# A change to a kernel

A Trainium2 kernel in raw Bass. Each change is traced through the code before it is run; then its result is given, and at the end why.

## The inputs

From the reference program:

~~~python
D_MODEL = 1024
BATCH = 1
SEQ = 256
DEPTH = 1
DEC_BATCH = 8
DEC_SEQ = 1
PAST_LEN = 256
PAGE_SIZE = 128
H_A = 4
DK_A = 128
DV_A = 128
W_A = H_A * DV_A
HGRN_CHUNK = 64
H_B = 4
DK_B = 64
DV_B = 2 * DK_B
QK_B = H_B * 2 * DK_B
W_B = H_B * DV_B
Q_BLOCK = 128
NEG_INF = -1e30
N_EXPERTS = 32
TOP_K = 4
D_FF = D_MODEL
SWIGLU_LIMIT = 7.0
SWIGLU_ALPHA = 1.702
MOE_BLOCK = 128
EPS = 1e-6
IN_SPLITS = (W_A, 2 * W_A, 3 * W_A, 4 * W_A, 4 * W_A + QK_B, 4 * W_A + 2 * QK_B,
             4 * W_A + 2 * QK_B + W_B, 4 * W_A + 2 * QK_B + W_B + D_MODEL)
D_IN = 4 * W_A + 2 * QK_B + W_B + 2 * D_MODEL
kernel_name = 'hgrn2_diffattn_moe_decoder_step'
~~~

The reference program's inputs, by name, type and shape:

~~~text
x_prompt: float32 [1, 256, 1024]
x_sample: float32 [8, 1, 1024]
cache_k: float32 [1, 20, 128, 4, 128]
cache_v: float32 [1, 20, 128, 4, 128]
state_hgrn: float32 [1, 8, 4, 128, 128]
page_table: int32 [8, 2]
c_prompt: float32 [1, 1024]
c_sample: float32 [8, 1024]
w_mod: float32 [1, 1024, 6144]
b_mod: float32 [1, 6144]
g_pre_mix: float32 [1, 1024]
g_post_mix: float32 [1, 1024]
g_pre_ffn: float32 [1, 1024]
g_post_ffn: float32 [1, 1024]
w_in: float32 [1, 1024, 5632]
hgrn_lb: float32 [2, 512]
g_hgrn: float32 [1, 4, 128]
lam_q1: float32 [1, 64]
lam_k1: float32 [1, 64]
lam_q2: float32 [1, 64]
lam_k2: float32 [1, 64]
g_subln: float32 [1, 128]
w_proj_a: float32 [1, 512, 1024]
w_proj_b: float32 [1, 512, 1024]
w_out: float32 [1, 1024, 1024]
w_router: float32 [1, 1024, 32]
b_router: float32 [1, 32]
w_gate_up: float32 [1, 32, 1024, 2048]
b_gate_up: float32 [1, 32, 2048]
w_down: float32 [1, 32, 1024, 1024]
b_down: float32 [1, 32, 1024]
~~~

## The kernel

This version passes the check below. Parts that the changes do not touch are left out, as marked.

~~~python
import math
from contextlib import ExitStack
import numpy as np
import concourse.bass as bass
from concourse import mybir
F32 = mybir.dt.float32
BF16 = mybir.dt.bfloat16
I32 = mybir.dt.int32
U32 = mybir.dt.uint32
ALU = mybir.AluOpType
ACT = mybir.ActivationFunctionType
AX = mybir.AxisListType.X
P = 128
D = 1024
KC = D // P
TP = 256
NS = 8
T = TP + NS
NCH = 3
# ... lines 20 to 27 left out
E = 32
TOPK = 4
M = 32
MAXB = E + T * TOPK // M + 1
# ... lines 32 to 37 left out
SLOT = 2048
# ... lines 39 to 44 left out
CONST_WIDTHS = [("ident", 128), ("onehot_e", E), ("ones", 128), ("tri", 128), ("iota_slot", M), ("iota_e", E),
                ("steps", 9), ("slot", 1), ("causal", 128), ("bias", H * 384), ("scan", T),
                ("sbias", PAST + 1), ("pair", 32), ("selt", NS), ("maps", 2), ("lamc", 2), ("valid", 2)]
CONST = {}
_at = 0
for _n, _w in CONST_WIDTHS:
    CONST[_n] = (_at, _w)
    _at += _w
NCONST = _at
def constants():
    c = np.zeros((P, NCONST), np.float32)
    def put(name, a):
        at, w = CONST[name]
        c[: a.shape[0], at:at + w] = a
    p = np.arange(P)
    put("ident", np.eye(P))
    put("ones", np.ones((P, P)))
    put("tri", (p[:, None] < p[None, :]).astype(np.float32))
    put("iota_slot", np.tile(np.arange(M), (P, 1)))
    put("iota_e", np.tile(np.arange(E), (P, 1)))
    put("causal", ((p[:, None] // CHUNK == p[None, :] // CHUNK) & (p[:, None] <= p[None, :])))
    slopes = 2.0 ** (-8.0 * np.arange(1, H + 1) / H)
    bias = np.zeros((P, H, 384))
# ... lines 68 to 103 left out
AUX_ORDER = ["vt"] + [f"xt{k}" for k in range(KC)] + """
# ... lines 105 to 108 left out
AUX_ORDER += "lp sm0 lc sm1 xs rt2 xa0 xa1 l0 rt0 xb0 xb1 l1 rt1".split()
CHUNKS = [2, 0, 1]
AUX = {n: i for i, n in enumerate(AUX_ORDER)}
# ... lines 112 to 114 left out
def build(nc, a, o):
    ctx = ExitStack()
    with ctx:
        def sb(name, shape, dt=F32):
            return ctx.enter_context(nc.sbuf_tensor(name, shape, dt))
        sems = {}
        def S(name):
            if name not in sems:
                sems[name] = ctx.enter_context(nc.semaphore(name))
            return sems[name]
        big = sb("big", [P, (NSLOT - 1) * UNIT])
        late = big[:, 0:8 * SLOT]
        ring = big[:, 8 * SLOT:12 * SLOT]
        low = {}
        at = 12 * SLOT
        for n, w in (("x", NCH * D), ("gates", 2 * KC * T), ("agT", H * T), ("va", 2 * W), ("vb", 2 * W), ("vas", W),
                     ("vbs", W), ("lamv", 256), ("cT", KC * 32), ("vrows", P), ("VTs", 72), ("VT", P)):
            low[n] = big[:, at:at + w]
            at += w
        assert at <= 9 * UNIT, at
        x = low["x"].rearrange("p (c d) -> p c d", c=NCH)
# ... lines 136 to 144 left out
        cst = sb("cst", [P, NCONST])
        wide = sb("wide", [P, NCH * D])
        hTG = sb("hTG", [P, KC * T + 2 * D])
        hT = hTG[:, 0:KC * T].rearrange("p (k t) -> p k t", k=KC)
        mod = sb("mod", [P, 3, 512])
        gpost = sb("gpost", [P, 512])
        gpre = sb("gpre", [P, 512])
        G = hTG[:, KC * T:KC * T + 2 * D].rearrange("p (s n) -> p s n", s=2)
        att_even = sb("att", [P, 2, 384])
# ... lines 154 to 160 stand in the diff
                            for i in range(4))
        tab = sb("tab", [1, E + 2], I32)
        used_tab = sb("used_tab", [1, E], I32)
        pgt = sb("pgt", [1, NS * NPG], I32)
        x_spill = nc.dram_tensor("x_spill", (NS, D), F32, kind="Internal").ap()
        q_rows = nc.dram_tensor("q_rows", (NS, W), F32, kind="Internal").ap()
        g_rows = nc.dram_tensor("g_rows", (4, 9, D), F32, kind="Internal").ap()
        PB = [ctx.enter_context(nc.psum_tensor(f"PB{i}", [P, 512], F32)) for i in range(8)]
        def C(name, rows=P):
            at, w = CONST[name]
            return cst[0:rows, at:at + w]
# ... lines 172 to 181 left out
        at = base + 4096 + H * T
        KT_ = late[:, at:at + H * T].rearrange("p (h t) -> p h t", h=H)
# ... lines 184 to 193 left out
        eps = sb("eps", [P, 1])
# ... lines 195 to 198 left out
        xn = wide[:, :].rearrange("p (c d) -> p c d", c=NCH)
# ... lines 200 to 221 left out
        wr = sb("wr", [P, KC, E])
        wrA = C("scan")[:, 0:KC * E].rearrange("p (k e) -> p k e", k=KC)
        br = sb("br", [P, E])
        VC, VG1, VG2, VLB, VGA, VGB, NV = 0, 72, 80, 88, 96, 100, 101
        at += H * T
        assert at + 612 <= 8 * SLOT
        ssm = late[:, at:at + 612]
# ... lines 229 to 237 left out
        at = 0
        for n, w in (("ssq", 3), ("rs", 3), ("lb", 12), ("omlb", 4), ("lam", 8), ("egl", 16), ("nm", 16),
                     ("l", 16), ("r", 16), ("snm", 1), ("sl", 1), ("sr", 1), ("top", 24), ("idx", 24),
                     ("idf", 24), ("ge", 12), ("gs", 3), ("gr", 3), ("g", 12), ("grel", 12),
                     ("nb", 32), ("incl", 32), ("cmp", 32), ("first", NCH), ("y2", 6), ("vaT", 32), ("vbT", 32),
                     ("osa", 32), ("osb", 32), ("gsl", 1), ("coef", 1), ("s2", 6), ("rs2", 3), ("lcon", 2 * E), ("places", NCH * E)):
            sm[n] = (at, w)
            at += w
        assert at <= 672, at
        def sv(n, lo=0, hi=None, rows=P, r0=0):
            s, w = sm[n]
            return small[r0:rows, s + lo:s + (w if hi is None else hi)]
# ... lines 250 to 252 left out
        dead, _w = CONST["bias"]
        mo["lin"], mo["sig"] = (modf[:, 1024 + i * 256:1024 + (i + 1) * 256] for i in range(2))
        mo["y"] = tok[:, :]
        mo["y_part"] = cst[:, CONST["scan"][0] - 64:CONST["scan"][0] + 448]
        mo["eq"] = attf[:, 0:NCH * TOPK * M]
        mo["Pm"] = attf[:, 384:384 + NCH * M]
        mo["PgT"] = attf[:, 480:480 + T]
        b_down = [gpre[:, :], gpost[:, :]]
        gate_T = C("tri")[:, 0:NCH * E]
# ... lines 262 to 268 stand in the diff
        mo["eqG"] = cst[:, dead + 1088:dead + 1472]
        mo["Pg"] = cst[:, dead + 512:dead + 608]
        x1_last = modf[:, 0:D]
        squares = cst[:, dead:dead + 512]
# ... lines 273 to 281 stand in the diff
        def own_rows(tile, j):
            return tile[32 * j + 32 - NS:32 * j + 32, :].rearrange("t (u w) -> t u w", u=4)
        def own_cols_of(rows, j):
            return rows.rearrange("t (u g w) -> t g u w", u=4, g=4)[:, j]
        def x1_of(c):
            return x1_last if c == 1 else wide[:, 2 * D:3 * D]
        x1r = big[:, 3 * UNIT:3 * UNIT + 256]
        g2r = big[:, 4 * UNIT:4 * UNIT + 2 * D].rearrange("p (s d) -> p s d", s=2)
        outr = big[:, 5 * UNIT:5 * UNIT + NCH * D].rearrange("p (c d) -> p c d", c=NCH)
# ... lines 291 to 293 left out
        DN, MISC, ACC2 = (PB[5 + ((AUX["rt1"] + 2) + i) % 3] for i in range(3))
# ... lines 295 to 304 left out
        def aux(name):
            return PB[5 + (AUX[name] + 1) % 3]
        rows_of = [P, P, NS]
        def after_unit(n):
# ... lines 309 to 313 left out
            if u[0] == "in" and u[1] == FIRST:
                return "aux_full", AUX["r4"] + 1
# ... lines 316 to 325 left out
        def _(sp):
# ... lines 327 to 342 left out
            for dst, src in ((vrows[VC:VC + 8, :], a["c_prompt"].rearrange("a (k p) -> (a k) p", p=P)),
                             (vrows[VC + 8:VC + 72, :], a["c_sample"].rearrange("a (k p) -> (a k) p", p=P)),
                             (cst[:, 0:P + E], a["consts"][:, 0:P + E])):
                sp.dma_start(dst, src).then_inc(S("small_loaded"), 16)
            sp.dma_start(x[:, 0:2, :], a["x_prompt"][0].rearrange("(c p) d -> p c d", p=P)).then_inc(S("x_loaded"), 16)
            for n, u in enumerate(UNITS):
# ... lines 349 to 353 left out
                dst = slot(n % 4)
                if u[0] == "mod":
                    src = wmod[:, u[2], u[1] * 2048:(u[1] + 1) * 2048]
                elif u[0] == "sc":
                    src = wmod[:, 2 * u[1]:2 * u[1] + 2, D:2 * D]
                    dst = dst.rearrange("p (k n) -> p k n", k=2)
                elif u[0] == "in":
                    src = win[:, :, u[1] * 512 + u[2] * 256:u[1] * 512 + (u[2] + 1) * 256]
                    dst = dst.rearrange("p (k n) -> p k n", k=KC)
                elif u[0] == "pb":
                    w = a["w_proj_b"][0].rearrange("(h p) n -> p h n", p=P)
                    src = w[:, :, u[1] * 512:(u[1] + 1) * 512]
                    dst = dst.rearrange("p (h n) -> p h n", h=H)
                else:
                    src = a["w_out"][0, u[1] * 256:(u[1] + 1) * 256, :].rearrange("(k p) n -> p k n", p=P)
                    dst = dst.rearrange("p (k n) -> p k n", k=2)
                sp.dma_start(dst, src).then_inc(S(f"piece{n % 4}_landed"), 16)
# ... lines 371 to 393 left out
            sp.wait_ge(S("x_spilled"), 16 * 4)
            sp.wait_ge(S("h2_ready"), 2)
            sp.wait_ge(S("x1_half"), 4)
            sp.wait_ge(S("aux_full"), AUX["l1"] + 1)
            load_unit(9)
            sp.wait_ge(S("tab_ready"), 1)
            for n in range(NSLOT, NLOAD):
                e, u = (n - NSLOT) // NU, (n - NSLOT) % NU
                if n == NSLOT or u == 0:
                    before = sp.value_load(used_tab[0:1, e:e + 1], min_val=0, max_val=NU * MAXB)
# ... lines 404 to 406 left out
                else:
                    src = a["w_down"][0, E - 1, 4 * P:8 * P, :].rearrange("(p r) n -> p (r n)", r=4)
                    for i, (r0, r1) in enumerate(LAST_ROWS):
                        cols = slice(r0 * D, r1 * D)
                        sp.dma_start(unit_slot(n)[:, cols], src[:, cols]).then_inc(S(f"piece{i}_landed"), 16)
            before = sp.value_load(used_tab[0:1, E - 2:E - 1], min_val=0, max_val=NU * MAXB)
            sp.wait_ge(S("w_used"), before + NU)
            sp.dma_start(g2r[:, 0, :], bass.AP(g_rows.tensor, 9 * D, [[0, P], [1, D]])).then_inc(S("g2_loaded"), 16)
            for j in range(4):
                cols = slice(j * 256, (j + 1) * 256)
                sp.dma_start(x1r[32 * j:32 * j + NS, :], x_spill[:, cols]).then_inc(S("x1_back"), 16)
                sp.dma_start(g2r[32 * j:32 * j + NS, 1, 0:256], g_rows[1, 1:9, cols]).then_inc(S("g2_loaded"), 16)
# ... lines 419 to 424 left out
        def _(pool):
# ... lines 426 to 428 left out
            pool.memset(mod[:, 1:3, :], 0.0).then_inc(S("zeroed"), 1)
            pool.wait_ge(S("hT_ready"), KC)
            pool.wait_ge(S("sh1_landed"), 32)
            pool.wait_ge(S("zeroed"), 1)
# ... lines 433 to 442 left out
            for j in range(2):
                src = bass.AP(a["g_pre_ffn"].tensor, j * 512, [[0, 32], [1, 512]])
                pool.dma_start(gpre[32 * j:32 * j + 32, :], src).then_inc(S("gpost_loaded"), 16)
            pool.dma_start(wr[:, :, :], a["w_router"][0].rearrange("(k p) e -> p k e", p=P)).then_inc(S("wr_loaded"), 16)
# ... lines 447 to 450 left out
            def pages(b, dst, cache, sem):
                for g in range(NPG):
                    page = pool.value_load(pgt[0:1, b * NPG + g:b * NPG + g + 1], min_val=0,
                                           max_val=a["cache_k"].shape[1] - 1)
                    src = a[cache][0, bass.ds(page, 1), :, :, :].rearrange("a p h n -> p (a h n)")
                    pool.dma_start(dst[:, b % 2, g, :], src).then_inc(S(f"{sem}{b % 2}_loaded"), 16)
# ... lines 457 to 485 left out
                    pool.dma_start(S0[:, h % 2, :, :], st_in[h + 2]).then_inc(S(f"s0_{h % 2}_loaded"), 16)
            pool.wait_ge(S("mod_free"), 3)
            for which, (g, first) in enumerate(((1, 0), (2, 2), (1, 2), (2, 0))):
                for i in range(2):
                    j = first + i
# ... lines 491 to 505 stand in the diff
            for half in range(2):
                for q in range(2):
                    src = a["w_router"][0].rearrange("(q v j w) e -> v q w j e", q=2, v=2, j=4)[half, q]
                    pool.dma_start(wr_s[64 * half:64 * half + 64, q * P:(q + 1) * P].rearrange("w (j e) -> w j e", j=4),
                                   src).then_inc(S("sffn_loaded"), 16)
            for which, parts in ((3, ffn_scale), (2, ffn_shift)):
# ... lines 512 to 520 stand in the diff
            pool.wait_ge(S("cst_loaded"), 16)
            pool.tensor_copy(sel[:, :], C("onehot_e", 96)).then_inc(S("sel_ready"), 1)
            pool.wait_ge(S("h2_ready"), NCH)
            pool.wait_ge(S("aux_full"), AUX["rt1"] + 1)
            for j in range(4):
                for half in range(2):
                    pool.dma_start(b_down[half][32 * j:32 * j + 32, :], a["b_down"][0, :, half * 512:(half + 1) * 512]
                                   ).then_inc(S("bdown_loaded"), 16)
        @block.tensor
        def _(pe):
            def begin(name):
                if AUX[name] >= 3:
                    pe.wait_ge(S("aux_free"), AUX[name] - 2)
                return aux(name)
            def full(mm):
                mm.then_inc(S("aux_full"), 1)
# ... lines 537 to 542 left out
            def idle_products(n):
                for _ in range(n):
                    pe.matmul(PB[3][:, :], zeros[:, :], biases[:, 0:512], start=True, stop=True)
# ... lines 546 to 549 left out
            def first_bias(bank, kind):
                pe.wait_ge(S("bmod_loaded"), 16)
                for j in range(4):
                    pe.matmul(bank[32 * j:32 * j + 32, 0:256], ident[0:4, j:j + 1].to_broadcast([4, 32]),
                              mod[0:4, 0, kind * 256:(kind + 1) * 256], start=True, stop=False,
                              tile_position=(0, 32 * j))
# ... lines 556 to 718 left out
            def sample_rows(name):
                bank = begin(name)
                pe.wait_ge(S("proj_free" if name == "vas" else "kk_ready"), PROJ["vas"] + 1 if name == "vas" else 1)
                for h in range(H):
                    out = bank[32 * h:32 * h + NS, 0:P]
                    if name == "vas":
                        mm = pe.matmul(out, C("selt"), tok[:, h * P:(h + 1) * P], start=True, stop=True,
                                       tile_position=(0, 32 * h))
# ... lines 727 to 735 left out
            def outer(pair, b):
                banks = [begin(f"ou{2 * pair + i}{b}") for i in range(2)]
                pe.wait_ge(S("aux_free"), AUX["kks"] + 1)
# ... lines 739 to 763 left out
            def out_b(h):
                bank = begin(f"ob{h}")
                pe.wait_ge(S("aux_free"), AUX[f"pt{h}"] + 1)
# ... lines 767 to 815 left out
            def logit_const_parts():
                bank = begin("lp")
                pe.wait_ge(S("wr_loaded"), 32)
                pe.wait_ge(S("aux_free"), AUX["mt1"] + 1)
# ... lines 820 to 864 left out
            def branch(name, src, first):
                for s in range(KC):
                    if first + s == 2:
# ... lines 868 to 873 left out
                    i = first + s
# ... lines 875 to 902 left out
            def group_sum(name, sums, step):
                bank = begin(name)
                pe.wait_ge(S("samples_act"), step)
                for j in range(4):
                    mm = pe.matmul(bank[32 * j:32 * j + 32, 0:1], C("onehot_e"), sums, start=True, stop=True)
# ... lines 908 to 914 left out
            def sample_logits():
# ... lines 916 to 918 left out
                for q in range(2):
                    for j in range(4):
                        at = (4 * q + j) * E
                        mm = pe.matmul(bank[0:32, 0:E], h2sT[:, q * P + 32 * j:q * P + 32 * j + 32], wr_s[:, at:at + E],
                                       start=(at == 0), stop=(at == 7 * E))
# ... lines 924 to 940 left out
            def logits(c):
                bank = begin(f"rt{c}")
                pe.wait_ge(S(f"x1T{c}_copied"), 3)
                full(pe.matmul(bank[:, 0:E], lparts[:, c, :], C("onehot_e"), start=True, stop=True))
            def zero(bank, n):
                pe.matmul(bank[:, 0:n], zeros[:, :], biases[:, 0:n], start=True, stop=False)
            def add_zeros(n):
                for _ in range(n):
                    pe.matmul(acc(0, 0), zeros[:, :], biases[:, 0:512], start=False, stop=False)
# ... lines 950 to 965 left out
            out_rows(1, 1, 4, KC - 1)
            logits(0)
            out_rows(1, 1, KC - 1, KC).then_inc(S("yo_full"), 1)
            for half in range(2):
                zero(acc(0, half), 512)
# ... lines 971 to 983 stand in the diff
            pe.wait_ge(S("squares_ready"), 8)
# ... lines 985 to 996 stand in the diff
                for c in range(2):
                    for half in range(2):
                        for j in range(4):
                            rows = slice(32 * j, 32 * j + 32)
                            pe.matmul(acc(c, half)[rows, :], gate_T[rows, c * E:(c + 1) * E], b_down[half][rows, :],
                                      start=False, stop=False, tile_position=(32 * j, 32 * j))
                for j in range(4):
                    rows = slice(32 * j, 32 * j + 32)
                    pe.matmul(ACC2[32 * j:32 * j + NS, 0:256], gate_T[rows, 3 * E - NS:3 * E],
                              b_down[j // 2][rows, (j % 2) * 256:(j % 2 + 1) * 256],
                              start=False, stop=False, tile_position=(32 * j, 32 * j))
            def groups(row):
                return row.rearrange("p (t u h j c) -> p t j h u c", t=2, u=2, h=2, j=2)
            def gather():
# ... lines 1011 to 1015 left out
                for j in range(4):
                    rows = slice(32 * j, 32 * j + 32)
                    by_row = sh2[rows, :].rearrange("t (u i r) -> t u r i", u=4, r=2)
                    mm = pe.matmul(MISC[rows, 0:256], mo["Pm"][rows, 2 * M:3 * M], by_row, start=False, stop=True,
                                   tile_position=(32 * j, 32 * j))
                mm.then_inc(S("gathered"), 1)
            def scatter_prompt(last, chunks=(0, 1)):
                for c in chunks:
                    for half in range(2):
                        rows = slice(64 * half + 32 * c, 64 * half + 32 * c + 32)
                        mm = pe.matmul(acc(c, half), mo["PgT"][rows, c * P:(c + 1) * P], mo["y"][rows, :],
                                       start=False, stop=last, tile_position=(64 * half + 32 * c, 0))
                return mm
            def scatter_samples(last):
                for j in range(4):
                    rows = slice(32 * j, 32 * j + 32)
                    mm = pe.matmul(ACC2[32 * j:32 * j + NS, 0:256], mo["PgT"][rows, TP:T],
                                   mo["y"][rows, (j % 2) * 256:(j % 2 + 1) * 256], start=False, stop=last,
                                   tile_position=(32 * j, 32 * j))
                mm.then_inc(S("scattered"), 1)
            def gates_T():
                for c in range(2):
                    for j in range(4):
                        pe.matmul(GU[32 * j:32 * j + 32, c * P:(c + 1) * P], mo["Pg"][:, c * M:(c + 1) * M],
                                  ident, start=True, stop=True, tile_position=(0, 32 * j))
                for j in range(4):
                    mm = pe.matmul(GU[32 * j:32 * j + 32, TP:T], mo["Pg"][0:32, 2 * M:3 * M], C("selt", 32),
                                   start=True, stop=True, tile_position=(0, 32 * j))
# ... lines 1044 to 1084 left out
                                               start=(u == 0 and r < 2), stop=(u == 1 and r >= 2))
                        mm.then_inc(S("w_used"), 1)
            add_zeros(2)
            pe.wait_ge(S("P_ready"), 1)
            pe.wait_ge(S("h2_ready"), NCH)
# ... lines 1090 to 1096 stand in the diff
            for e in range(E):
                if e == 2:
                    down_biases()
                if e == 0:
                    with pe.Fori(0, blocks_of_first) as b:
                        gate_up(e, b)
                        pe.wait_ge(S("tab_ready"), 1)
                        pe.reg_load(blocks_of_first, tab[0:1, 1:2])
                        rest(e, b)
                    continue
                first = pe.value_load(tab[0:1, e:e + 1], min_val=0, max_val=MAXB)
                last = pe.value_load(tab[0:1, e + 1:e + 2], min_val=1, max_val=MAXB)
                with pe.Fori(first, last) as b:
                    gate_up(e, b)
                    rest(e, b)
            nblocks = pe.value_load(tab[0:1, E:E + 1], min_val=1, max_val=MAXB)
            pe.wait_ge(S("pgT_ready"), nblocks + 1)
            pe.wait_ge(S("y_copied"), nblocks)
            pe.matmul(GU[0:32, 0:P], C("onehot_e"), ident, start=True, stop=True)
            for j in range(4):
                rows = slice(64 * (j // 2), 64 * (j // 2) + 64)
                mm = pe.matmul(ACC2[32 * j:32 * j + NS, 0:256], mo["PgT"][rows, TP:T],
                               mo["y_part"][rows, (j % 2) * 256:(j % 2 + 1) * 256], start=False, stop=True,
                               tile_position=(64 * (j // 2), 32 * j))
            mm.then_inc(S("scattered"), 1)
            for c in range(2):
                for half in range(2):
                    rows = slice(64 * half, 64 * half + 64)
                    mm = pe.matmul(acc(c, half), mo["PgT"][rows, c * P:(c + 1) * P], mo["y_part"][rows, :],
                                   start=False, stop=True, tile_position=(64 * half, 0))
# ... lines 1127 to 1132 left out
        def _(act):
            chain = {}
            def do(ins, sem="act_link"):
                chain[sem] = chain.get(sem, 0) + 1
                ins.then_inc(S(sem), 1)
                act.wait_ge(S(sem), chain[sem])
            for dst, src in ((vrows[VG1:VG1 + 8, :], a["g_pre_mix"].rearrange("a (k p) -> (a k) p", p=P)),
# ... lines 1140 to 1143 left out
                act.dma_start(dst, src).then_inc(S("small_loaded"), 16)
            act.dma_start(x[0:NS, 2, :], a["x_sample"][:, 0, :]).then_inc(S("x_loaded"), 16)
# ... lines 1146 to 1158 left out
            for k in range(KC):
                act.wait_ge(S("aux_full"), AUX[f"xt{k}"] + 1)
                act.wait_ge(S("aux_free"), AUX[f"xt{k}"])
# ... lines 1162 to 1169 left out
            def take(dst, name, j, func=ACT.Copy, **kw):
                do(act.activation(dst[:, j, :], bank(f"{name}{j % 8}")[:, 0:T], func, **kw), "proj_free")
# ... lines 1172 to 1178 left out
            def take_rows(name, dst):
                for c in range(2):
                    do(act.activation(dst[:, c, :], bank(f"{name}{c}")[:, :], ACT.Copy), "proj_free")
                if name == "va":
                    act.wait_ge(S("aux_full"), AUX["vbT"] + 1)
                do(act.activation(tok[:, :], bank(f"{name}s")[:, :], ACT.Copy), "proj_free")
            for j in range(H):
                take(QT, "bq", j, scale=0.125)
                if j == 1:
                    act.wait_ge(S("sh1_landed"), 32)
                    act.dma_start(cst[:, P + E:], a["consts"][:, P + E:]).then_inc(S("cst_loaded"), 16)
# ... lines 1190 to 1231 left out
            act.wait_ge(S("aux_free"), AUX["ob3"] + 1)
# ... lines 1233 to 1245 left out
            act.wait_ge(S("aux_free"), AUX["na0"])
            for i in range(3):
                act.wait_ge(S("aux_full"), AUX[f"na{i}"] + 1)
# ... lines 1249 to 1256 left out
            def x1_square(c, i):
                act.wait_ge(S("x1_half"), 2 * c + i + 1)
                cols = slice(i * 512, (i + 1) * 512)
                do(act.activation(squares[:, :], x1_of(c)[:, cols], ACT.Square,
                                  accum_out=sv("s2", 2 * c + i, 2 * c + i + 1)), "squares_ready")
            def sum_root(name, c, at):
                act.wait_ge(S("squares_summed"), at)
                do(act.activation(sv(name, c, c + 1), sv(name, c, c + 1), ACT.Sqrt, scale=1.0 / D,
                                  bias=eps[:, :]), "roots_ready")
            def group_root(name, bank):
                act.wait_ge(S("aux_full"), AUX[bank] + 1)
                act.wait_ge(S("aux_free"), AUX[bank])
                do(act.activation(sv(name, 2, 3), aux(bank)[:, 0:1], ACT.Sqrt, scale=1.0 / D, bias=eps[:, :]), "samples_act")
                act.nop().then_inc(S("aux_free"), 1)
            def x1T_copy(c, i, name):
                act.wait_ge(S("aux_full"), AUX[name] + 1)
                act.wait_ge(S("aux_free"), AUX[name])
# ... lines 1274 to 1276 left out
            def parts_copy(c):
                act.wait_ge(S("aux_full"), AUX[f"l{c}"] + 1)
                act.wait_ge(S("aux_free"), AUX[f"l{c}"])
                do(act.activation(lparts[:, c, :], aux(f"l{c}")[:, 0:P], ACT.Copy), f"x1T{c}_copied")
# ... lines 1281 to 1283 left out
            act.wait_ge(S("aux_full"), AUX["lp"] + 1)
            act.wait_ge(S("aux_free"), AUX["lp"])
            do(act.activation(sv("lcon", E, 2 * E), aux("lp")[:, 0:E], ACT.Copy), "samples_act")
# ... lines 1287 to 1291 left out
            do(act.activation(squares[:, 0:256], sx1, ACT.Square, accum_out=sv("s2", 4, 5)), "samples_act")
            group_root("rs2", "sm1")
            act.wait_ge(S("aux_full"), AUX["xs"] + 1)
# ... lines 1295 to 1314 left out
            act.wait_ge(S("P_ready"), 1)
            do(act.activation(places.rearrange("p c e -> p (c e)"), GU[:, 0:NCH * E], ACT.Copy), "samples_act")
            for step, c in enumerate(CHUNKS):
                act.wait_ge(S("top_ready"), step + 1)
                do(act.activation(sv("ge", 4 * c, 4 * c + 4), sv("top", 8 * c, 8 * c + 4), ACT.Exp,
# ... lines 1320 to 1326 stand in the diff
                                         scale=ALPHA)
# ... lines 1328 to 1337 stand in the diff
                act.wait_ge(S("scattered"), nblocks + 2 + c)
                for half in range(2):
                    if half:
                        act.wait_ge(S("gain_read"), 2 * c + 2)
                    do(act.activation(out_sq, acc(c, half), ACT.Square,
# ... lines 1343 to 1365 left out
        def _(dve):
            chain = {}
            def do(ins, sem="dve_link"):
                chain[sem] = chain.get(sem, 0) + 1
                ins.then_inc(S(sem), 1)
                dve.wait_ge(S(sem), chain[sem])
            def bank(name):
                dve.wait_ge(S("aux_full"), AUX[name] + 1)
# ... lines 1374 to 1379 left out
            def stt(out, x0, s, x1, op0, op1, sem="dve_link"):
                do(dve.scalar_tensor_tensor(out, x0, s, x1, op0, op1), sem)
            def copy(out, in_, sem="dve_link"):
                do(dve.tensor_copy(out, in_), sem)
            do(dve.memset(zeros[:, :], 0.0))
# ... lines 1385 to 1402 left out
            do(dve.tensor_reduce(sv("ssq", 1, 2), hTf[:, D:2 * D], AX, ALU.add), "ssq_zero")
# ... lines 1404 to 1408 left out
            def mod_rows(g):
# ... lines 1410 to 1416 left out
                else:
                    tt(mod[64:128, g, :], mod[64:128, g, :], gpost[64:128, :], ALU.mult)
                    stt(mod[0:64, g, :], mod[0:64, g, :], 1.0, gpre[0:64, :], ALU.add, ALU.mult)
                dve.nop().then_inc(S("mod_free"), 1)
            def scale_cols(A, b4, kind, gains):
                src = b4.rearrange("p (q j r) -> p j q r", q=4, j=4)[:, 2 * kind:2 * kind + 2, :, 0:9]
                for j in range(2):
                    g = VT[:, gains + 4 * j:gains + 4 * j + 4].unsqueeze(2).to_broadcast([P, 4, 9])
                    stt(A[:, 4 * j:4 * j + 4, :], src[:, j], 1.0, g, ALU.add, ALU.mult)
# ... lines 1426 to 1436 left out
            for q in range(2):
                g = VT[:, VG1 + q:VG1 + 8:2].unsqueeze(2).to_broadcast([P, 4, 9])
                stt(A1[:, q:KC:2, :], src[:, q], 1.0, g, ALU.add, ALU.mult)
            dve.wait_ge(S("aux_free"), AUX["mt0"])
# ... lines 1441 to 1470 left out
            for i in range(2):
                tt(lamv[:, 2 * i, :], lamv[:, 2 * i, :], lamv[:, 2 * i + 1, :], ALU.mult)
                do(dve.tensor_reduce(sv("lam", i, i + 1), lamv[:, 2 * i, :], AX, ALU.add))
# ... lines 1474 to 1476 left out
            for i in range(2):
                cols = slice(i * D, (i + 1) * D)
# ... lines 1479 to 1495 left out
            def biased(h, m):
                i = 2 * h + m
                b = bank(f"sc{h}{m}")
                at, _w = CONST["bias"]
# ... lines 1500 to 1608 left out
            for c in range(2):
                b = bank(f"as{c}")
                for h in range(H):
                    do(dve.copy_predicated(A_rows[:, c, h, :], C("causal").bitcast(U32), b[:, h * P:(h + 1) * P]))
                free()
            def chunk_state(c):
                b = bank(f"kv{c}")
                for h in range(H):
# ... lines 1617 to 1619 left out
                    else:
                        i = h * NHC + c
                        stt(SA[:, c, h, :], SA[:, c - 1, h, :], sv("egl", i, i + 1), kv, ALU.mult, ALU.add)
# ... lines 1623 to 1627 left out
            def sample_states(pair, b2):
                for h in range(2 * pair, 2 * pair + 2):
                    dve.wait_ge(S(f"s0_{h % 2}_loaded"), 16 * (pair + 1))
                    b = bank(f"ou{h}{b2}")
                    for i in range(4):
                        s = 4 * b2 + i
                        stt(S0[:, h % 2, s, :], S0[:, h % 2, s, :], FG[:, h, TP + s:TP + s + 1],
# ... lines 1635 to 1638 left out
            def head_sum(branch, msf):
                for i in range(3):
                    cols = slice(i * 352, (i + 1) * 352)
                    ts(msf[:, cols], bank(f"n{branch}{i}")[:, 0:352], 1.0 / DV, None, ALU.mult)
                    free()
                dve.nop().then_inc(S("ms_ready"), 1)
            def head_norm(branch, OT, ms, msf):
# ... lines 1646 to 1648 left out
                else:
                    for h in range(H):
                        stt(OT[:, h, :], OT[:, h, :], sv("gsl"), ms[:, h, :], ALU.mult, ALU.mult)
# ... lines 1652 to 1684 left out
            tt(wrA[:, :, :], wr[:, :, :], A2[:, :, 0:1].to_broadcast([P, KC, E]), ALU.mult)
# ... lines 1686 to 1696 left out
            for h in range(H):
                stt(OA[:, h, :], OA[:, h, :], VT[:, VGA + h:VGA + h + 1], agT[:, h, :], ALU.mult, ALU.mult)
# ... lines 1699 to 1708 left out
            def y_gain(c, i):
                dve.wait_ge(S("squares_ready"), 4 * c + i + 1)
                dve.wait_ge(S("g1_loaded"), 48)
                cols = slice(i * 512, (i + 1) * 512)
                tt(xn[:, c, cols], PB[2 * c + i][:, :], G[:, 0, cols], ALU.mult)
# ... lines 1714 to 1717 left out
            def residual(c):
                dve.wait_ge(S("roots_ready"), 2 * c + 1)
                do(dve.reciprocal(sv("rs", c, c + 1), sv("rs", c, c + 1)))
                for i in range(2):
                    cols = slice(i * 512, (i + 1) * 512)
                    stt(x1_of(c)[:, cols], xn[:, c, cols], sv("rs", c, c + 1), x1_of(c)[:, cols], ALU.mult, ALU.add,
# ... lines 1724 to 1735 left out
            def h2_rows(c):
                for lo, hi, row in ffn_shift:
                    stt(xn[:, c, lo:hi], xn[:, c, lo:hi], sv("rs2", c, c + 1), row, ALU.mult, ALU.add)
                dve.nop().then_inc(S("h2_ready"), 1)
            def read_logits(c):
                stt(lg[:, c, :], bank(f"rt{c}")[:, 0:E], sv("rs2", c, c + 1), sv("lcon", 0, E), ALU.mult, ALU.add)
                dve.wait_ge(S("aux_free"), AUX[f"rt{c}"])
                free()
            def route(c):
                do(dve.max(sv("top", 8 * c, 8 * c + 8), lg[:, c, :]))
                do(dve.max_index(sv("idx", 8 * c, 8 * c + 8).bitcast(U32), sv("top", 8 * c, 8 * c + 8), lg[:, c, :]))
                copy(sv("idf", 8 * c, 8 * c + 8), sv("idx", 8 * c, 8 * c + 8).bitcast(U32))
                if c == 2:
                    ts(sv("idf", 8 * c, 8 * c + 8), sv("idf", 8 * c, 8 * c + 8), C("valid")[:, 0:1], C("valid")[:, 1:2],
# ... lines 1750 to 1757 stand in the diff
            dve.wait_ge(S("sgain_loaded"), 16 * 8)
            tt(sh2, PB[4][:, 0:256], sgain, ALU.mult)
            dve.wait_ge(S("samples_act"), 3)
            do(dve.reciprocal(sv("rs", 2, 3), sv("rs", 2, 3)))
            stt(sx1, sh2, sv("rs", 2, 3), sx1, ALU.mult, ALU.add, "sx1_ready")
            dve.wait_ge(S("sffn_loaded"), 16 * 12)
            tt(sh2, sx1, sscale, ALU.mult)
            tt(sv("lcon", 0, E), bank("lc")[:, 0:E], br[:, :], ALU.add)
            dve.wait_ge(S("aux_free"), AUX["lc"])
# ... lines 1767 to 1769 left out
            stt(sh2, sh2, sv("rs2", 2, 3), sshift, ALU.mult, ALU.add, "h2_ready")
# ... lines 1771 to 1797 left out
            iota = C("iota_slot").unsqueeze(1).to_broadcast([P, NCH * TOPK, M])
            eq3 = mo["eq"].rearrange("p (g m) -> p g m", m=M)
            g3 = sv("grel").unsqueeze(2).to_broadcast([P, NCH * TOPK, M])
            ge3 = sv("ge").unsqueeze(2).to_broadcast([P, NCH * TOPK, M])
            eq_sum = mo["eq"].rearrange("p (c k m) -> p c m k", c=NCH, k=TOPK)
            P3 = mo["Pm"].rearrange("p (c m) -> p c m", c=NCH)
            eqG3 = mo["eqG"].rearrange("p (g m) -> p g m", m=M)
            eqG_sum = mo["eqG"].rearrange("p (c k m) -> p c m k", c=NCH, k=TOPK)
            Pg3 = mo["Pg"].rearrange("p (c m) -> p c m", c=NCH)
# ... lines 1807 to 1813 stand in the diff
            dve.wait_ge(S("counts_full"), 2)
            tt(over, DN[:, 0:E].unsqueeze(2).to_broadcast([P, E, 9]),
               C("steps").unsqueeze(1).to_broadcast([P, E, 9]), ALU.is_gt)
            do(dve.tensor_reduce(sv("nb"), over, AX, ALU.add))
            do(dve.tensor_tensor_scan(sv("incl"), C("ones")[:, 0:E], sv("nb"), 0.0, ALU.mult, ALU.add))
            do(dve.memset(tab[0:1, :], 0))
            dve.wait_ge(S("gathered"), 1)
            dve.transpose(mo["xT"], MISC[:, 0:256]).then_inc(S("xT_ready"), 1)
            copy(tab[0:1, 1:E + 1], sv("incl", rows=1))
            ts(tab[0:1, E + 1:E + 2], sv("incl", E - 1, E, rows=1), -1.0, None, ALU.add)
# ... lines 1824 to 1831 left out
            stt(place, sv("cmp").unsqueeze(1).to_broadcast([P, NCH, E]), float(M), places, ALU.mult, ALU.add)
            tt(picked, onehot, place.unsqueeze(2).to_broadcast([P, NCH, TOPK, E]), ALU.mult)
            do(dve.tensor_reduce(sv("grel"), picked.rearrange("p c k e -> p (c k) e"), AX, ALU.add))
            ts(sv("grel", 2 * TOPK, 3 * TOPK), sv("grel", 2 * TOPK, 3 * TOPK), C("valid")[:, 1:2], None, ALU.add)
            do(dve.tensor_tensor(eq3, iota, g3, ALU.is_equal))
            for step, c in enumerate(CHUNKS):
# ... lines 1838 to 1841 left out
                tt(pick, onehot[:, c, :, :], sv("ge", 4 * c, 4 * c + 4).unsqueeze(2).to_broadcast([P, TOPK, E]), ALU.mult)
                do(dve.tensor_reduce(lg[:, c, :], pick.rearrange("p k e -> p e k"), AX, ALU.add))
            do(dve.transpose(gate_T, lg.rearrange("p c e -> p (c e)")))
            dve.nop().then_inc(S("gate_T_ready"), 1)
            nblocks = dve.value_load(tab[0:1, E:E + 1], min_val=1, max_val=MAXB)
            before_last = dve.value_load(tab[0:1, E + 1:E + 2], min_val=1, max_val=MAXB)
            def expert_block(b):
# ... lines 1849 to 1855 left out
                dve.tensor_reduce(P3, eq_sum, AX, ALU.add).then_inc(S("P_ready"), 1)
                dve.wait_ge(S("gates_turned"), b + 1)
                dve.tensor_reduce(Pg3, eqG_sum, AX, ALU.add).then_inc(S("pg_ready"), 1)
# ... lines 1859 to 1878 left out
            with dve.Fori(0, before_last) as b:
# ... lines 1880 to 1885 left out
            expert_block(before_last)
            dve.wait_ge(S("x1_back"), 64)
            dve.wait_ge(S("g2_loaded"), 80)
            def gained(c, half):
                cols = slice(half * 512, (half + 1) * 512)
                tt(outr[:, c, cols], acc(c, half), g2r[:, 0, cols], ALU.mult, "gain_read")
# ... lines 1892 to 1895 left out
            def finished(c):
                do(dve.reciprocal(sv("rs", c, c + 1), sv("rs", c, c + 1)))
                stt(outr[:, c, :], outr[:, c, :], sv("rs", c, c + 1), x1_of(c), ALU.mult, ALU.add, "final_ready")
            dve.wait_ge(S("m2_ready"), 1)
            tt(outr[:, 2, 0:256], ACC2[:, 0:256], g2r[:, 1, 0:256], ALU.mult, "gain_read")
            for c in range(2):
                dve.wait_ge(S("scattered"), nblocks + 2 + c)
# ... lines 1903 to 1912 left out
            stt(outr[:, 2, 0:256], outr[:, 2, 0:256], sv("rs", 2, 3), x1r, ALU.mult, ALU.add, "final_ready")
_INS = ["x_prompt", "x_sample", "cache_k", "cache_v", "state_hgrn", "page_table", "c_prompt", "c_sample",
# ... lines 1915 to 1933 left out
~~~

## The check

Each version is built for the chip and then run in the instruction-level simulator with its race detector on. The run must end, and the outputs must be finite and agree with the reference within bounds. A version can fail by a data race, a semaphore race, a deadlock, NaN or inf, wrong values, a read of memory that it has not written, or a refusal by the build. The simulator fills memory that was never written with NaN and refuses most reads of bytes that still belong to an earlier tile.

## Change 1, to the kernel above

~~~diff
--- before.py
+++ after.py
@@ -154,7 +154,8 @@
         tok = sb("tok", [P, W])
         biases = sb("biases", [96, 2 * D], BF16)
         sel = sb("sel", [96, E], BF16)
-        zeros = sb("zeros", [96, P], BF16)
+        zeros_mask = sb("zeros", [P, P + NCH * E], BF16)
+        zeros = zeros_mask[0:96, NCH * E:]
         small = sb("small", [P, 672])
         mod_cols4 = sb("mod_cols4", [P, 4 * KC * 9])
         A1, SH1, A2, SH2 = (mod_cols4[:, i * KC * 9:(i + 1) * KC * 9].rearrange("p (k r) -> p k r", k=KC)
@@ -262,7 +263,9 @@
         mo["xT"] = cst[:, dead:dead + 256]
         mo["actT"] = cst[:, dead + 256:dead + 512]
         onehot = cst[:, dead + 512:dead + 896].rearrange("p (c k e) -> p c k e", c=NCH, k=TOPK)
-        mask = cst[:, dead + 896:dead + 992].rearrange("p (c e) -> p c e", c=NCH)
+        at, w = CONST["causal"]
+        tri_h, ones_h = (cst[:, at:at + w].bitcast(BF16)[:, i * P:(i + 1) * P] for i in range(2))
+        mask_h = zeros_mask[:, 0:NCH * E].rearrange("p (c e) -> p c e", c=NCH)
         lg = cst[:, dead + 992:dead + 1088].rearrange("p (c e) -> p c e", c=NCH)
         picked = cst[:, dead + 1088:dead + 1472].rearrange("p (c k e) -> p c k e", c=NCH, k=TOPK)
         place = mo["Pm"].rearrange("p (c e) -> p c e", c=NCH)
@@ -273,9 +276,9 @@
         ffn_scale = [(0, 768, attf), (768, D, C("sbias")[:, 0:256])]
         ffn_shift = [(0, 512, tok[:, :]), (512, D, gpost[:, :])]
         sh2 = mod_cols4[:, 0:256]
-        sx1 = wr[:, :, :].rearrange("p k e -> p (k e)")
+        sx1 = gpre[:, 256:512]
         sgain, sscale = (G[:, 1, 256 * i:256 * (i + 1)] for i in range(2))
-        lparts = gpre[:, 256:512].rearrange("p (c t) -> p c t", c=2)
+        lparts = wr[:, :, :].rearrange("p k e -> p (k e)").rearrange("p (c t) -> p c t", c=2)
         places = sv("places").rearrange("p (c e) -> p c e", c=NCH)
         sshift, h2sT = modf[:, 1024:1280], modf[:, 1280:1536]
         wr_s = gpre[:, 0:KC * E]
@@ -491,15 +494,19 @@
                     pool.dma_start(g_rows[which, :, i * 512:(i + 1) * 512],
                                    mod[32 * j:32 * j + 9, g, :]).then_inc(S("rows_stored"), 16)
             pool.wait_ge(S("osa_used"), H)
+            pool.tensor_copy(tri_h, C("tri")).then_inc(S("sel_ready"), 1)
+            pool.tensor_copy(ones_h, C("ones")).then_inc(S("sel_ready"), 1)
             pool.wait_ge(S("rows_stored"), 144)
             pool.dma_start(G[:, 0, :], bass.AP(g_rows.tensor, 0, [[0, P], [1, D]])).then_inc(S("g1_loaded"), 16)
             for c in range(2):
                 pool.dma_start(x1_of(c), a["x_prompt"][0, c * P:(c + 1) * P, :]).then_inc(S("g1_loaded"), 16)
             pool.wait_ge(S("s0_ready"), H)
             pool.memset(G[:, 1, 0:512], 0.0).then_inc(S("zeroed"), 1)
-            pool.wait_ge(S("zeroed"), 2)
+            pool.memset(sx1, 0.0).then_inc(S("zeroed"), 1)
+            pool.wait_ge(S("zeroed"), 3)
             for j in range(4):
-                pool.dma_start(own_rows(sgain, j), own_cols_of(g_rows[0, 1:9, :], j)).then_inc(S("sgain_loaded"), 16)
+                for dst, src in ((sgain, g_rows[0, 1:9, :]), (sx1, a["x_sample"][:, 0, :])):
+                    pool.dma_start(own_rows(dst, j), own_cols_of(src, j)).then_inc(S("sgain_loaded"), 16)
             for j in range(4):
                 for dst, src in ((sscale, g_rows[3, 1:9, :]), (sshift, g_rows[2, 1:9, :])):
                     pool.dma_start(own_rows(dst, j), own_cols_of(src, j)).then_inc(S("sffn_loaded"), 16)
@@ -512,9 +519,6 @@
                 for lo, hi, dst in parts:
                     pool.dma_start(dst, bass.AP(g_rows.tensor, which * 9 * D + lo, [[0, P], [1, hi - lo]])
                                    ).then_inc(S("ffn_loaded"), 16)
-            pool.wait_ge(S("aux_full"), AUX["lp"] + 1)
-            for j in range(4):
-                pool.dma_start(own_rows(sx1, j), own_cols_of(a["x_sample"][:, 0, :], j)).then_inc(S("sgain_loaded"), 16)
             pool.wait_ge(S("sx1_ready"), 1)
             for j in range(4):
                 pool.dma_start(own_cols_of(x_spill, j), own_rows(sx1, j)).then_inc(S("x_spilled"), 16)
@@ -971,13 +975,15 @@
             add_zeros(3)
             cols = [GU[:, c * E:(c + 1) * E] for c in range(NCH)]
             sums = DN[:, 0:E]
+            pe.wait_ge(S("sel_ready"), 2)
             pe.wait_ge(S("mask_ready"), 2)
             for j in range(4):
-                pe.matmul(cols[2][32 * j:32 * j + 32, :], C("tri", 32)[:, 0:32], mask[0:32, 2, :],
+                pe.matmul(cols[2][32 * j:32 * j + 32, :], tri_h[0:32, 0:32], mask_h[0:32, 2, :],
                           start=True, stop=True, tile_position=(0, 32 * j))
             for c in range(2):
-                pe.matmul(cols[c], C("ones", 32), mask[0:32, 2, :], start=True, stop=False, tile_position=(0, 0))
-                pe.matmul(cols[c], C("tri") if c == 0 else C("ones"), mask[:, 0, :], start=False, stop=(c == 0))
+                pe.matmul(cols[c], ones_h[0:32, :], mask_h[0:32, 2, :], start=True, stop=False, tile_position=(0, 0))
+                pe.matmul(cols[c], tri_h if c == 0 else ones_h, mask_h[:, 0, :], start=False, stop=(c == 0))
+            add_zeros(5)
             x1_T(1, "xb0", "xb1")
             add_zeros(3)
             logit_parts(1)
@@ -985,12 +991,12 @@
             for half in range(2):
                 zero(acc(1, half), 512)
             logits(1)
-            pe.matmul(sums, C("ones", 32), mask[0:32, 2, :], start=True, stop=False, tile_position=(0, 0))
-            pe.matmul(sums, C("ones"), mask[:, 0, :], start=False, stop=False)
-            add_zeros(7)
+            pe.matmul(sums, ones_h[0:32, :], mask_h[0:32, 2, :], start=True, stop=False, tile_position=(0, 0))
+            pe.matmul(sums, ones_h, mask_h[:, 0, :], start=False, stop=False)
+            add_zeros(9)
             pe.wait_ge(S("mask_ready"), 3)
-            pe.matmul(cols[1], C("tri"), mask[:, 1, :], start=False, stop=True).then_inc(S("counts_full"), 1)
-            pe.matmul(sums, C("ones"), mask[:, 1, :], start=False, stop=True).then_inc(S("counts_full"), 1)
+            pe.matmul(cols[1], tri_h, mask_h[:, 1, :], start=False, stop=True).then_inc(S("counts_full"), 1)
+            pe.matmul(sums, ones_h, mask_h[:, 1, :], start=False, stop=True).then_inc(S("counts_full"), 1)
             def down_biases():
                 pe.wait_ge(S("bdown_loaded"), 16 * 8)
                 pe.wait_ge(S("gate_T_ready"), 1)
@@ -1090,7 +1096,7 @@
             gather()
             pe.wait_ge(S("aux_free"), AUX["rt1"] + 1)
             zero(ACC2, 256)
-            pe.wait_ge(S("sel_ready"), 1)
+            pe.wait_ge(S("sel_ready"), 3)
             blocks_of_first = pe.alloc_register("blocks_of_first")
             pe.reg_mov(blocks_of_first, 1)
             pe.wait_ge(S("samples_act"), 7)
@@ -1320,7 +1326,8 @@
                                   bias=sv("gr", c, c + 1), accum_out=sv("gs", c, c + 1)), "ge_ready")
             act.wait_ge(S("tab_ready"), 1)
             nblocks = act.value_load(tab[0:1, E:E + 1], min_val=1, max_val=MAXB)
-            with act.Fori(0, nblocks) as b:
+            before_last = act.value_load(tab[0:1, E + 1:E + 2], min_val=1, max_val=MAXB)
+            def gate_block(b):
                 act.wait_ge(S("w_used"), b * NU + 4)
                 for h in range(2):
                     sig = act.activation(mo["sig"][64 * h:64 * h + 64, :], GU[0:64, h * 256:(h + 1) * 256], ACT.Sigmoid,
@@ -1328,10 +1335,16 @@
                 sig.then_inc(S("sig_ready"), 1)
                 act.wait_ge(S("gates_turned"), b + 2)
                 act.activation(mo["PgT"], GU[:, 0:T], ACT.Copy).then_inc(S("pgT_ready"), 1)
+            def down_block(b):
                 act.wait_ge(S("w_used"), b * NU + NU)
                 act.wait_ge(S("y_ready"), b + 1)
                 act.activation(mo["y_part"], DN[:, :], ACT.Copy).then_inc(S("y_copied"), 1)
+            with act.Fori(0, before_last) as b:
+                gate_block(b)
+                down_block(b)
+            gate_block(before_last)
             do(act.activation(sv("sl"), eps[:, :], ACT.Sqrt))
+            down_block(before_last)
             act.wait_ge(S("scattered"), nblocks + 1)
             do(act.activation(out_sq[:, 0:256], ACC2[:, 0:256], ACT.Square, accum_out=sv("y2", 4, 5)), "m2_ready")
             for c in range(2):
@@ -1750,8 +1763,9 @@
                        ALU.mult, ALU.add)
                 tt(onehot[:, c, :, :], C("iota_e").unsqueeze(1).to_broadcast([P, TOPK, E]),
                    sv("idf", 8 * c, 8 * c + 4).unsqueeze(2).to_broadcast([P, TOPK, E]), ALU.is_equal)
-                do(dve.tensor_reduce(mask[:, c, :], onehot[:, c, :, :].rearrange("p k e -> p e k"), AX, ALU.add),
-                   "mask_ready")
+                with nc.allow_low_precision(reason="zeros and ones, exact in any format"):
+                    do(dve.tensor_reduce(mask_h[:, c, :], onehot[:, c, :, :].rearrange("p k e -> p e k"), AX, ALU.add),
+                       "mask_ready")
             def top_less(c):
                 ts(sv("gr", c, c + 1), sv("top", 8 * c, 8 * c + 1), -1.0, None, ALU.mult, sem="top_ready")
             dve.wait_ge(S("samples_act"), 2)
@@ -1807,7 +1821,7 @@
             pos = GU[:, 0:NCH * E].rearrange("p (c e) -> p c e", c=NCH)
             do(dve.memset(mo["PgT"], 0.0), "pgT_ready")
             dve.wait_ge(S("counts_full"), 1)
-            stt(sv("first"), pos[:, :, 0], 1.0, mask[:, :, 0], ALU.add, ALU.mult)
+            stt(sv("first"), pos[:, :, 0], 1.0, mask_h[:, :, 0], ALU.add, ALU.mult)
             do(dve.scalar_tensor_tensor(P3, C("iota_slot").unsqueeze(1).to_broadcast([P, NCH, M]), 1.0,
                                         sv("first").unsqueeze(2).to_broadcast([P, NCH, M]), ALU.add, ALU.is_equal), "P_ready")
             over = mo["eq"][:, 0:9 * E].rearrange("p (e s) -> p e s", e=E)
~~~

### Trace

1. The hunks in order.
- (a) `zeros` becomes a slice of `zeros_mask` [128, 224] BF16.
- (b) `mask` becomes `mask_h`, columns 0:96 of it. `tri_h` and `ones_h` are BF16 views over the bytes of `causal`.
- (c) `sx1` moves from `wr` to `gpre[:, 256:512]`, and `lparts` moves from there to `wr`.
- (d) Pool gains two copies (`sel_ready`), a memset of `sx1` (`zeroed`) and an earlier load of `sx1` (`sgain_loaded`).
- (e) Pool loses the `AUX["lp"] + 1` wait and the late `sx1` load.
- (f) PE counting matmuls use BF16 operands, filler counts change, and `sel_ready` waits are 2 and then 3.
- (g) ACT peels its last block and moves a Sqrt between its halves.
- (h) DVE writes and reads `mask_h`.

2. Shapes of (a) and (b). `zeros_mask` has 128 + 96 = 224 columns, so `zeros_mask[0:96, 96:]` is [96, 128], the old shape. Growth is 448 − 256 = 192 bytes per partition. Widths before `causal` are 128+32+128+128+32+32+9+1 = 490, so it starts at byte 1960, a multiple of 4 within `cst`. Its 128 fp32 words hold 256 BF16 values, exactly two 128-wide tables. `dead` starts at 618, beyond them.

3. Is `mask_h` written before it is read? `memset(zeros)` covers only columns 96:224. Each reduce writes `mask_h[:, c, :]` on all partitions and signals `mask_ready`. PE waits for 2 before chunks 2 and 0, and for 3 before chunk 1. The DVE read `mask_h[:, :, 0]` follows `counts_full`, after all three. Values are 0 or 1, and `allow_low_precision` surrounds the narrow output. Both matmul operands are BF16 in every changed call, and the sums stay fp32 in PSUM. No stale column is read.

4. `tri_h` and `ones_h`. Pool reads `tri` and `ones` and writes SBUF, so PSUM is not involved. The printed `causal` readers are the `copy_predicated` calls. Pool's guard is `osa_used >= H`, whose increments are left out, so whether that follows the last causal read and `cst_loaded` cannot be settled from print. Later `gate_T` overwrites `tri`. PE's `sel_ready >= 2` precedes its `counts_full` increments, and DVE waits on those before the transpose, so the Pool read is done.

5. Can `sel_ready` reach 2 by the wrong increments? The copies are issued as tri, ones, sel. The third stands behind Pool waits on `rows_stored`, `s0_ready` and `sx1_ready`, and PE later asks for 3. GpSimd's queue is FIFO, so 2 means the first two. Nothing that leads to `sx1_ready` in the printed lines needs PE to be past that wait.

6. Loading `sx1`. `sgain_loaded` was 4 + 4 transfers and is now 4 × 2 = 8; DVE's `16 * 8` = 128 still matches. `zeroed` runs 1 (mod), 2 (G), 3 (sx1), and Pool waits for 3 before the loads. Older `gpre` users in `mod_rows` precede Pool's `mod_free >= 3`, which already protects the `wr_s` load into the neighbouring half. Each `own_rows` is 8 rows of 4 × 64, equal to the source pattern. Rows not loaded are zero.

7. `lparts` in `wr`. 2 × 128 = 256 = KC × E. The wait removed from Pool marked the end of the `lp` matmuls. ACT's own `parts_copy(c)` waits for `l0` or `l1`, later in AUX order than `lp`. DVE's read of `wr` into `wrA` comes before PE can use `wrA`, by its name the operand of `logit_parts`, whose body is left out. Overwriting `wr` here raises no visible conflict.

8. What else uses the new home of `sx1`? `b_down = [gpre[:, :], gpost[:, :]]`, so the `b_down` load overwrites columns 256:512. Previously that half held `lparts`, whose last reader is `logits(1)`, and Pool's `AUX["rt1"] + 1` wait closed it. The readers now include:
- DVE's `tt(sh2, sx1, sscale)` stands before its `h2_ready` increment.
- ACT's Square stands before the `sm1` root on the route to `rs2` for samples.
- Pool's own DMA `dma_start(own_cols_of(x_spill, j), own_rows(sx1, j))` reads `sx1` and increments `x_spilled`.

9. Is the third reader finished before the `b_down` write? Pool's sequence after it is `cst_loaded`, the `sel` copy, `h2_ready >= 3`, `aux_full >= rt1 + 1`, then writes to `gpre[32*j:32*j+32, :]`. For j = 0 the spill reads rows 24..31, columns 256:512; the write covers rows 0..31, columns 0:512. The bytes overlap for every j.

10. Which wait includes `x_spilled`? The printed one is SP's `wait_ge(S("x_spilled"), 16 * 4)`, ahead of `load_unit(9)`. Pool has none. `h2_ready` comes from DVE compute depending on `sx1_ready`, a signal that starts the spill rather than ends it. `rt1` needs `x1T1_copied`, which comes from ACT copies. SP's wait leads to later weight loads and not visibly to either signal. Neither wait proves that the spill finished reading.

11. Does sharing the Pool queue order them? The Trainium skill's DMA page says that within one queue of one SDMA engine descriptors start in order but are pipelined, and that nothing orders DMAs across the 16 engines; the completion semaphore is the ordering available. The spill's 8-row pieces and the 32-row writes need not use the same engines for the same bytes. The write is therefore unordered against the read. In the old layout the spill read `wr`, which `b_down` never touched, so this pair is new.

12. ACT peel. DVE already loads `tab[E+1]` with the same bounds. With N blocks the loop runs 0..N−2 and the peel N−1: `w_used` waits are (N−1)·NU + 4, then N·NU; `y_ready` is N; increments of `sig_ready`, `pgT_ready` and `y_copied` remain N each. The Sqrt touches only `sl` and uses `act_link`. With N = 1 `before_last` would be 0, which the `min_val=1` of its load excludes, as in DVE's own peel. Balanced.

13. PE fillers. `add_zeros` writes `acc(0, 0)` with zero products, already used so in this stretch; the totals only lengthen time.

14. Weighing. Counts, shapes and BF16 operands close. The `osa_used` guard is partly unseen. The leading fault is the unordered pair of step 11: the spill DMA reading `sx1` in `gpre` and the `b_down` DMA writing it, with `x_spilled` awaited only on SP. In time the spill probably ends much earlier, so values would likely survive, but a detector working from semaphore order should report it. The forecast is a data race, with the remaining doubt being whether the detector takes same-queue DMAs as ordered.

Verdict before the run: it fails with a data race (chance of passing: 35 in 100).

### Result

The version failed with a data race.

~~~text
RaceCondition: Single-core race (core 0)
WRITE(gpre) without proper synchronization with prior op READ(gpre) that updates x_spilled to 16, but this WRITE only waited on x_spilled >= 0. Both are SDMA packets (numbered per (queue, engine) ring, over the whole run, in the order their producers registered them): prior is packets on SWDGE queue 0 (qPoolDynamic) engines 8,9,10,11,12,13,14,15 (#104 on engine 0); current is packets on SWDGE queue 0 (qPoolDynamic) engines 0,1,2,3,4,5,6,7,8,9,10,11,12,13,14,15 (#108 on engine 0): the two DMAs spray these bytes over their engines differently (or the simulator does not know which engine moves wh [cut]
Prior Instruction I-1778 :  PL DMACopy wait:S[sx1_ready]>=1 out=[dt.float32@x_spill_set:[[256, 32], [1, 1], [1, 64]]] in=[dt.float32@gpre_set+12544:[[512, 8], [64, 4], [1, 64]]] queue=qPoolDynamic mode=Copy oob_is_err=True cce_op=AluOpType.bypass single_packet=False ant_dge_precooked=False  update:S[x_spilled]+=16
Current Instruction I-1786 :  PL DMACopy wait:S[aux_full]>=84 out=[dt.float32@gpre_set:[[512, 32], [1, 512]]] in=[dt.float32@in_b_down_set:[[1024, 32], [1, 512]]] queue=qPoolDynamic mode=Copy oob_is_err=True cce_op=AluOpType.bypass single_packet=False ant_dge_precooked=False  update:S[bdown_loaded]+=16
~~~

## Trying a fix

Steps 9 to 11 found this. I-1778, a spill read of `gpre` with step 512 and 8 rows, raises `x_spilled` to 16; I-1786, the `b_down` write, waited for 0 of it. Pool needs all four spills, 64, before that write.

~~~diff
--- before.py
+++ after.py
@@ -527,4 +527,5 @@
             pool.wait_ge(S("h2_ready"), NCH)
             pool.wait_ge(S("aux_full"), AUX["rt1"] + 1)
+            pool.wait_ge(S("x_spilled"), 16 * 4)
             for j in range(4):
                 for half in range(2):
~~~

Four spills of 16 give exactly 64, the count SP already awaits, so every read of `sx1` has completed before `gpre` is overwritten. The spills precede the wait on Pool and depend on nothing after it, so no deadlock arises. A second fault may have been hidden: the unprinted increments of `osa_used` guard the writes over `causal`, and the later expert blocks had perhaps not run. Those doubts are modest. Chance of passing: 87 in 100.

The patched version passed the check.

The run confirms that Pool's wait for 64 of `x_spilled` orders the spill reads before the `b_down` writes; the patched version was not run on a chip. The patch cures the fault and keeps the change whole. It also holds the `gpost` loads, which do not touch `sx1`, so any overlap of those with the spills is given up. The wait could equally stand just before the `aux_full` wait.

## Why change 1 failed

The deciding rule comes from the Trainium skill's DMA page: nothing orders DMAs across engines, and the completion semaphore is the order available. Within one ring a later write does come after an earlier read, but the message puts the spill read on engines 8 to 15 and the write on engines 0 to 15. It says that the two spray these bytes over their engines differently, or that the simulator does not know the engine; the line is cut there. Either way, one ring cannot be relied on.

Before the change `sx1` lay in `wr`, which `b_down` does not touch, and `lparts` in `gpre` was covered by the `rt1` wait. A chip has the same hazard: bias values could be spilled as residual rows (not run).

The trace in hindsight. The forecast before the first run was right, for the reported cause. Steps 8 to 11 decided it, and they hold. Recounted: 490 words before `causal`, 192 bytes of growth, 8 `sgain_loaded` transfers making 128, and three `zeroed` increments.

Step 14's doubt about same-queue DMAs is settled: a later write follows an earlier read within one ring, but not where the two spread over engines differently. Its remark that values would likely survive was not run. Steps 4 and 7 rested partly on left-out lines, the `osa_used` increments and the body of `logit_parts`; the patched version, which keeps those lines, shows no fault there in the simulator.

To carry over. When a buffer moves into memory that is overwritten later, list every reader of the buffer, outgoing DMAs included, and find for each an order from its completion to the overwrite, directly or through a chain of waits. For a DMA read before a DMA write, a shared queue gives that order only where the read and the write of each byte go through the same ring.
